# A change to a kernel

A Trainium2 kernel in Tile. Each change is traced through the code before it is run; then its result is given, and at the end why.

## The inputs

From the reference program:

~~~python
D_MODEL = 2048
BATCH = 1
SEQ = 256
DEPTH = 2
DEC_BATCH = 1
DEC_SEQ = 32
PAST_LEN = 256
CHUNK = 64
Q_BLOCK = 128
N_MIXERS = 2
N_RG = (DEPTH + 1) // 2
N_ATTN = DEPTH // 2
D_RNN = D_MODEL
RG_BLOCKS = 16
RG_BLK = D_RNN // RG_BLOCKS
RG_CONV_W = 4
RG_C = 8.0
N_HEADS = 8
HEAD_DIM = D_MODEL // (2 * N_HEADS)
D_ATT = 2 * N_HEADS * HEAD_DIM
D_FF = 5632
FFN_CONV_W = 3
EPS = 1e-6
NEG_INF = -1e30
kernel_name = "hybrid_rglru_diffattn_convffn_stream_step"
_drawn_inputs = setup_inputs
def setup_inputs(seed: int = 0) -> dict:
    key = jax.random.key(seed)
    ks = jax.random.split(key, 32)
    f32 = jnp.float32
    nrm = lambda k, shape, s: jax.random.normal(k, shape, f32) * s
    u_lam = jax.random.uniform(ks[13], (N_RG, D_RNN), f32, minval=0.9, maxval=0.999)
    return {
        "x_prompt": nrm(ks[0], (BATCH, SEQ, D_MODEL), 1.0),
        "x_sample": nrm(ks[1], (DEC_BATCH, DEC_SEQ, D_MODEL), 1.0),
        "state_rglru_conv": nrm(ks[2], (N_RG, DEC_BATCH, RG_CONV_W - 1, D_RNN), 1.0),
        "state_rglru_h": nrm(ks[3], (N_RG, DEC_BATCH, D_RNN), 0.5),
        "cache_attn_k": nrm(ks[4], (N_ATTN, DEC_BATCH, PAST_LEN, 2 * N_HEADS, HEAD_DIM), 1.0),
        "cache_attn_v": nrm(ks[5], (N_ATTN, DEC_BATCH, PAST_LEN, N_HEADS, 2 * HEAD_DIM), 1.0),
        "state_ffn_conv": nrm(ks[6], (DEPTH, DEC_BATCH, FFN_CONV_W - 1, 2 * D_FF), 1.0),
        "rg_norm": 1.0 + nrm(ks[7], (N_RG, D_MODEL), 0.02),
        "rg_w_in": nrm(ks[8], (N_RG, D_MODEL, 2 * D_RNN), D_MODEL ** -0.5),
        "rg_conv_w": nrm(ks[9], (N_RG, RG_CONV_W, D_RNN), RG_CONV_W ** -0.5),
        "rg_conv_b": nrm(ks[10], (N_RG, D_RNN), 0.01),
        "rg_gate_w": nrm(ks[11], (N_RG, RG_BLOCKS, RG_BLK, 2 * RG_BLK), RG_BLK ** -0.5),
        "rg_gate_b": nrm(ks[12], (N_RG, RG_BLOCKS, 2 * RG_BLK), 0.01),
        "rg_log_lambda": jnp.log(u_lam) - jnp.log1p(-u_lam),
        "rg_w_out": nrm(ks[14], (N_RG, D_RNN, D_MODEL), D_RNN ** -0.5),
        "at_norm": 1.0 + nrm(ks[15], (N_ATTN, D_MODEL), 0.02),
        "at_w_qkv": nrm(ks[16], (N_ATTN, D_MODEL, 3 * D_ATT), D_MODEL ** -0.5),
        "at_lambda": nrm(ks[17], (N_ATTN, 4, HEAD_DIM), 0.1),
        "at_subln": 1.0 + nrm(ks[18], (N_ATTN, 2 * HEAD_DIM), 0.02),
        "at_w_out": nrm(ks[19], (N_ATTN, D_ATT, D_MODEL), D_ATT ** -0.5),
        "ffn_norm": 1.0 + nrm(ks[20], (DEPTH, D_MODEL), 0.02),
        "ffn_w_up": nrm(ks[21], (DEPTH, D_MODEL, 2 * D_FF), D_MODEL ** -0.5),
        "ffn_conv_w": nrm(ks[22], (DEPTH, FFN_CONV_W, 2 * D_FF), FFN_CONV_W ** -0.5),
        "ffn_conv_b": nrm(ks[23], (DEPTH, 2 * D_FF), 0.01),
        "ffn_w_down": nrm(ks[24], (DEPTH, D_FF, D_MODEL), D_FF ** -0.5),
        "final_norm": 1.0 + nrm(ks[25], (D_MODEL,), 0.02),
    }
def setup_inputs(seed=0):
    import zlib
    import numpy as np
    out = dict(_drawn_inputs(seed))
    spreads = {}
    factors = {'rg_gate_b': 8.0,
     'at_norm': 2.732,
     'at_subln': 5.736,
     'ffn_conv_b': 4.666,
     'final_norm': 2.722}
    for name, (base, spread) in spreads.items():
        noise = np.random.default_rng([zlib.crc32(name.encode()), seed]).standard_normal(out[name].shape)
        drawn = base * np.exp(spread * noise) if base else spread * noise
        out[name] = __import__('jax').numpy.asarray(drawn.astype(out[name].dtype))
    for name, factor in factors.items():
        out[name] = (out[name] * factor).astype(out[name].dtype)
    return out
~~~

## The kernel

This version passes the check below.

~~~python
import math
from contextlib import ExitStack
import numpy as np
import concourse.bacc as bacc
import concourse.bass as bass
import concourse.tile as tile
from concourse import bass_utils, mybir
from concourse.masks import make_identity
F32 = mybir.dt.float32
F32R = mybir.dt.float32r
I32 = mybir.dt.int32
AF = mybir.ActivationFunctionType
OP = mybir.AluOpType
AX = mybir.AxisListType
P = 128
D = 2048
NS, NP = 32, 256
T = NS + NP
KC = D // P
DFF = 5632
NF = DFF // P
HALF = NF // 2
NH = 8
EPS = 1e-6
NEG = -1e30
LAM0 = 0.8 - 0.6 * math.exp(-0.3 * 1)
SCALE = 128.0 ** -0.5
REC_W = 296
REC_N = 292
REC_P = 36
UP_W = 292
UP_N = 290
UP_P = 34
RG_COLS = {}
FF_COLS = {}
def _cols(table, parts):
    off = 0
    for name, n in parts:
        table[name] = (off, n)
        off += n
    return off
N_RG = _cols(RG_COLS, [("norm", KC), ("cw", 4 * KC), ("cb", KC), ("gb", 2 * KC), ("ll", KC),
                       ("h0", KC), ("hist", 3 * KC), ("an", KC), ("sub", 2), ("fin", KC)])
N_FF = _cols(FF_COLS, [("n0", KC), ("n1", KC)]
             + [(f"{k}{l}", n * 2 * NF) for l in range(2) for k, n in (("w", 3), ("b", 1), ("h", 2))])
class Stream:
    def __init__(self):
        self.units = []
        self.pending = []
        self.done = set()
        self.seq = 0
    def at(self, due, fn):
        self.pending.append((due, self.seq, fn))
        self.seq += 1
    def chain(self, base, *stages):
        if stages:
            lag, fn = stages[0]
            def run():
                fn()
                self.chain(base, *stages[1:])
            self.at(base + lag, run)
    def run_due(self, now):
        while True:
            ready = [e for e in self.pending if e[0] <= now]
            if not ready:
                return
            e = min(ready, key=lambda a: (a[0], a[1]))
            self.pending.remove(e)
            e[2]()
    def force(self, keys):
        while any(k not in self.done for k in keys):
            e = min(self.pending, key=lambda a: (a[0], a[1]))
            self.pending.remove(e)
            e[2]()
def trunk(ctx, tc, d, prefetch=5, ahead=3):
    nc = tc.nc
    S = Stream()
    const = ctx.enter_context(tc.tile_pool(name="const", bufs=1))
    main = ctx.enter_context(tc.tile_pool(name="main", bufs=1))
    wpool = ctx.enter_context(tc.tile_pool(name="wpool", bufs=4))
    com = ctx.enter_context(tc.tile_pool(name="com", bufs=2))
    pacc = ctx.enter_context(tc.tile_pool(name="pacc", bufs=4, space=bass.MemoryType.PSUM))
    psS = ctx.enter_context(tc.tile_pool(name="psS", bufs=1, space=bass.MemoryType.PSUM))
    psA = ctx.enter_context(tc.tile_pool(name="psA", bufs=2, space=bass.MemoryType.PSUM))
    xx = [main.tile([P, 2 * T], F32, tag=f"x{c}", name=f"x{c}") for c in range(KC // 2)]
    x = [xx[c // 2][:, (c % 2) * T:(c % 2 + 1) * T] for c in range(KC)]
    xh = [main.tile([P, T], F32R, tag=f"xh{c}", name=f"xh{c}") for c in range(KC)]
    xl = [main.tile([P, T], F32R, tag=f"xl{c}", name=f"xl{c}") for c in range(KC)]
    Hh = [main.tile([P, T], F32R, tag=f"Hh{c}", name=f"Hh{c}") for c in range(KC)]
    Hl = [main.tile([P, T], F32R, tag=f"Hl{c}", name=f"Hl{c}") for c in range(KC)]
    crg = const.tile([P, N_RG], F32, tag="crg", name="crg")
    cff = const.tile([P, N_FF], F32, tag="cff", name="cff")
    ones = const.tile([P, P], F32, tag="ones", name="ones")
    ident = const.tile([P, P], F32, tag="ident", name="ident")
    lam = const.tile([P, 4], F32, tag="lam", name="lam")
    spc = const.tile([P, 5, KC], F32, tag="spc", name="spc")
    subc = const.tile([P, 2], F32, tag="subc", name="subc")
    st_conv = const.tile([P, KC, 2, 3], F32, tag="st_conv", name="st_conv")
    st_h = const.tile([P, KC, 2], F32, tag="st_h", name="st_h")
    st_ff = const.tile([P, 2 * NF, 2, 2], F32, tag="st_ff", name="st_ff")
    def rg(name, i, n=1):
        o = RG_COLS[name][0] + i
        return crg[:, o:o + n]
    def ff(name, i, n=1):
        o = FF_COLS[name][0] + i
        return cff[:, o:o + n]
    def r32(t):
        return t.bitcast(F32)
    def split(hi, lo, src):
        nc.scalar.activation(hi, src, AF.Copy)
        nc.vector.tensor_sub(lo, src, r32(hi))
    def norm_hi(c, gcol):
        nc.scalar.activation(xh[c], x[c], AF.Copy, scale=gcol)
    def norm_lo(c, gcol, key):
        nc.vector.scalar_tensor_tensor(xl[c], x[c], gcol, r32(xh[c]), op0=OP.mult, op1=OP.subtract)
        S.done.add((key, c))
    acc_box = {}
    def norm_sq(c, odd=False):
        sq = com.tile([P, T], F32, tag="sq", name="sq", bufs=4)
        nc.scalar.activation(sq, x[c], AF.Square)
        if c == 0:
            acc_box["a"] = com.tile([P, T], F32, tag="ssq", name="ssq", bufs=1)
            nc.gpsimd.tensor_copy(acc_box["a"], sq)
        elif odd:
            if c == 1:
                acc_box["b"] = rgp.tile([P, T], F32, tag="t", name="ssq1", bufs=4)
                nc.vector.tensor_copy(acc_box["b"], sq)
            else:
                nc.vector.tensor_add(acc_box["b"], acc_box["b"], sq)
        elif c == KC - 1:
            acc_box["b"] = sq
        else:
            nc.gpsimd.tensor_add(acc_box["a"], acc_box["a"], sq)
    def rsqrt_steps(total, n, tag):
        v = com.tile([P, T], F32, tag="nv", name="nv", bufs=1)
        z = com.tile([P, T], F32, tag="nz", name="nz", bufs=1)
        y = com.tile([P, T], F32, tag=tag, name=tag, bufs=1)
        def guess():
            nc.vector.tensor_scalar(v, total, 1.0 / n, EPS, op0=OP.mult, op1=OP.add)
            nc.vector.tensor_scalar(y.bitcast(I32), v.bitcast(I32), -0.5, float(0x5F3759DF),
                                    op0=OP.mult, op1=OP.add)
        def cubic():
            nc.vector.tensor_mul(z, y, y)
            nc.vector.tensor_mul(z, z, v)
            nc.vector.scalar_tensor_tensor(z, z, -10.0 / 3.0, z, op0=OP.add, op1=OP.mult)
            nc.vector.scalar_tensor_tensor(y, z, 5.0, y, op0=OP.add, op1=OP.mult)
        def newton():
            nc.vector.tensor_mul(z, y, y)
            nc.vector.scalar_tensor_tensor(z, z, -0.5 * (3.0 / 8.0) ** 3, v, op0=OP.mult, op1=OP.mult)
            nc.vector.scalar_tensor_tensor(y, z, 1.5 * 3.0 / 8.0, y, op0=OP.add, op1=OP.mult)
        return y, guess, cubic, newton
    rb_box = {}
    def norm_row(key):
        ps = psA.tile([P, 512], F32, tag="A", name="ssq_ps")
        nc.tensor.matmul(ps[:, :T], ones, acc_box["a"], start=True, stop=False)
        nc.tensor.matmul(ps[:, :T], ones, acc_box["b"], start=False, stop=True)
        rb_box["r"], *steps = rsqrt_steps(ps[:, :T], D, "rb")
        for f in steps:
            f()
        S.done.add((key, "r"))
    def evac_scaled(dst, ps, key):
        S.force([(key, "r")])
        nc.vector.tensor_mul(dst, ps, rb_box["r"][:, :ps.shape[-1]])
    def tile_units(src, m, k0, cuts, hi, lo, need, done, bank=None):
        st = {"ps": None, "bank": bank}
        out = []
        n = sum(cuts)
        a = 0
        for w in cuts:
            ks = list(range(a, a + w))
            out.append(dict(src=src[m, :, (k0 + a) * P:(k0 + a + w) * P], ks=ks, hi=hi, lo=lo, st=st,
                            first=a == 0, last=a + w == n, need=[need(k) for k in ks], done=done,
                            pre=None))
            a += w
        return out
    def phase(tiles, group):
        out = []
        head, rest = tiles[:group], tiles[group:]
        for i in range(max(len(t) for t in head)):
            for t in head:
                if i < len(t):
                    out.append(t[i])
        for t in rest:
            out += t
        S.units += out
        return out
    def residual_done(m, gcol, key, final, late=0):
        def done(i, ps):
            def s1():
                nc.vector.tensor_add(x[m], x[m], ps[:, :T])
                if final is None:
                    return
                if final:
                    norm_sq(m)
                    nc.scalar.activation(x[m], x[m], AF.Copy, scale=gcol)
                    S.done.add((key, m))
                    return
                if late == 0:
                    s2()
                else:
                    S.at(i + 1 + late, s2)
            def s2():
                norm_hi(m, gcol)
                norm_sq(m)
                S.at(i + 2 + late, lambda: norm_lo(m, gcol, key))
            S.at(i + 1, s1)
            if final is not None and m == KC - 1:
                S.at(i + 3, lambda: norm_row(key))
        return done
    rgp_cm = tc.tile_pool(name="rgp", bufs=2)
    rgp = rgp_cm.__enter__()
    pools = {"rg": (rgp_cm, rgp)}
    recbuf = [rgp.tile([P, REC_W], F32, tag=f"rec{i}", name=f"rec{i}", bufs=1) for i in range(2)]
    lamb = rgp.tile([P, 4, P], F32, tag="lamb", name="lamb", bufs=1)
    rgs = {}
    gws = {}
    def gate_weights_load(n):
        raw = rgp.tile([P, 256], F32, tag="gwr", name="gwr")
        nc.sync.dma_start(raw, d["w_gate"][n])
        gws[n] = raw
    def gate_weights_split(n):
        hi = rgp.tile([P, 256], F32R, tag="gwh", name="gwh")
        lo = rgp.tile([P, 256], F32R, tag="gwl", name="gwl")
        split(hi, lo, gws[n])
        gws[n] = (hi, lo)
    def rec_done(n):
        def done(i, ps):
            buf = recbuf[n % 2]
            e = rgs[n] = {}
            k = n % 2
            def s1():
                gate_weights_load(n)
                nc.gpsimd.tensor_copy(buf[:, 0:3], rg("hist", 3 * n, 3))
                S.force([("n0", "r")])
                rb = rb_box["r"]
                nc.vector.tensor_mul(buf[:, 3:35], ps[:, 0:NS], rb[:, 0:NS])
                nc.vector.tensor_mul(buf[:, 39:295], ps[:, NS:T], rb[:, NS:T])
                e["xc"] = rgp.tile([P, REC_N], F32, tag="xc", name="xc", bufs=4)
                nc.scalar.activation(e["xc"], buf[:, 0:REC_N], AF.Identity,
                                     scale=rg("cw", n), bias=rg("cb", n))
                nc.gpsimd.tensor_copy(st_conv[:, n, 0, :], buf[:, 292:295])
                nc.gpsimd.tensor_copy(st_conv[:, n, 1, :], buf[:, 32:35])
            def s2():
                for t in range(1, 4):
                    nc.vector.scalar_tensor_tensor(e["xc"], buf[:, t:t + REC_N], rg("cw", t * KC + n),
                                                   e["xc"], op0=OP.mult, op1=OP.add)
            def s3():
                e["h"] = rgp.tile([P, REC_N], F32R, tag="xch", name="xch")
                nc.scalar.activation(e["h"], e["xc"], AF.Copy)
                gate_weights_split(n)
            def s4():
                e["l"] = rgp.tile([P, REC_N], F32R, tag="xcl", name="xcl")
                nc.vector.tensor_sub(e["l"], e["xc"], r32(e["h"]))
            def s6():
                if k == 0:
                    gp = psS.tile([P, 2, 512], F32, tag="S", name="gate_ps")
                    e["gp"] = [gp[:, j, :REC_N] for j in range(2)]
                else:
                    e["gp"] = [psA.tile([P, 512], F32, tag="A", name="gate_ps")[:, :REC_N] for j in range(2)]
                wh, wl = gws[n]
                for j in range(2):
                    c0 = j * P
                    o = e["gp"][j]
                    nc.tensor.matmul(o, wh[:, c0:c0 + P], e["h"], start=True, stop=False)
                    nc.tensor.matmul(o, wh[:, c0:c0 + P], e["l"], start=False, stop=False)
                    nc.tensor.matmul(o, wl[:, c0:c0 + P], e["h"], start=False, stop=True)
            def s7():
                gp = e["gp"]
                r = rgp.tile([P, REC_N], F32, tag="r", name="r", bufs=2)
                e["i"] = rgp.tile([P, REC_N], F32, tag="ip", name="ip", bufs=4)
                nc.scalar.activation(r, gp[0], AF.Sigmoid, bias=rg("gb", 2 * n))
                nc.scalar.activation(e["i"], gp[1], AF.Sigmoid, bias=rg("gb", 2 * n + 1))
                e["t"] = rgp.tile([P, REC_N], F32, tag="t", name="t", bufs=4)
                nc.scalar.activation(e["t"], r, AF.Tanh, scale=spc[:, 0, n:n + 1])
                e["q"] = rgp.tile([P, REC_N], F32, tag="q", name="q", bufs=2)
                nc.scalar.activation(e["q"], e["t"], AF.Copy, bias=1.0)
                nc.gpsimd.tensor_mul(e["i"], e["i"], e["xc"])
            def s8():
                nc.vector.reciprocal(e["q"], e["q"])
                nc.gpsimd.tensor_mul(e["i"], e["i"], e["q"])
            def s9():
                e["a"] = rgp.tile([P, REC_N], F32, tag="a", name="a", bufs=4)
                nc.scalar.activation(e["a"], e["q"], AF.Copy, scale=2.0, bias=-1.0)
            w = (1, 2, 1, 1)[n] if n < 4 else 0
            stages = [(1, s1), (2, s2), (3, s3), (4, s4)]
            stages += [(t + w, f) for t, f in ((6, s6), (7, s7), (8, s8), (9, s9))]
            if k == 1:
                def s10():
                    for q in (n - 1, n):
                        u = rgs[q]
                        nc.scalar.activation(u["t"], u["t"], AF.Sqrt, scale=4.0)
                        nc.gpsimd.tensor_mul(u["i"], u["i"], u["t"])
                def s11(q):
                    def f():
                        u = rgs[q]
                        u["hs"] = rgp.tile([P, T], F32, tag="hs", name="hs", bufs=4)
                        nc.vector.tensor_tensor_scan(u["hs"][:, 0:NS], u["a"][:, 0:NS], u["i"][:, 0:NS],
                                                     rg("h0", q), op0=OP.mult, op1=OP.add)
                        nc.vector.tensor_tensor_scan(u["hs"][:, NS:T], u["a"][:, REC_P:REC_N],
                                                     u["i"][:, REC_P:REC_N], 0.0,
                                                     op0=OP.mult, op1=OP.add)
                        nc.gpsimd.tensor_copy(st_h[:, q, :], u["hs"][:, NS - 1:T:NP])
                        S.done.add(("hs", q))
                    return f
                stages += [(10 + w, s10), (11 + w, s11(n - 1)), (12 + w, s11(n))]
            S.chain(i + (1 if n < 2 else 0), *stages)
        return done
    def gate_done(n):
        def done(i, ps):
            e = {}
            k = n % 2
            def s1():
                e["y"] = rgp.tile([P, T], F32, tag="y", name="y", bufs=4)
                evac_scaled(e["y"], ps[:, :T], "n0")
            def s2():
                nc.scalar.activation(e["y"], e["y"], AF.Gelu_apprx_tanh)
            def s3():
                nc.gpsimd.tensor_mul(e["y"], e["y"], rgs[n]["hs"])
            def s4():
                nc.scalar.activation(Hh[n], e["y"], AF.Copy)
            def s5():
                nc.vector.tensor_sub(Hl[n], e["y"], r32(Hh[n]))
                S.done.add(("H0", n))
            w = 0 if k else 2
            S.at(i + 1, s1)
            S.at(i + 2 + w, s2)
            due = [i + 3 + w]
            def poll():
                if ("hs", n) in S.done:
                    s3()
                    S.chain(due[0], (1, s4), (2, s5))
                else:
                    due[0] += 1
                    S.at(due[0], poll)
            S.at(due[0], poll)
        return done
    ffx = {}
    def up_done(l, half, j, branch, pair):
        def done(i, ps):
            f = branch * NF + half * HALF + j
            key = f"n{2 * l + 1}"
            def s1():
                buf = pair.setdefault(("buf", branch), ffx["buf"][ffx["n"] % 3])
                ffx["n"] += 1
                nc.gpsimd.tensor_copy(buf[:, 0:2], ff(f"h{l}", 2 * f, 2))
                S.force([(key, "r")])
                rb = rb_box["r"]
                nc.vector.tensor_mul(buf[:, 2:34], ps[:, 0:NS], rb[:, 0:NS])
                nc.vector.tensor_mul(buf[:, 36:292], ps[:, NS:T], rb[:, NS:T])
                c = pair[branch] = ffx["pool"].tile([P, UP_N], F32, tag=f"c{branch}", name="c")
                nc.scalar.activation(c, buf[:, 0:UP_N], AF.Identity,
                                     scale=ff(f"w{l}", f), bias=ff(f"b{l}", f))
                nc.gpsimd.tensor_copy(st_ff[:, f, 0, :], buf[:, 290:292])
                nc.gpsimd.tensor_copy(st_ff[:, f, 1, :], buf[:, 32:34])
            def s2():
                c, buf = pair[branch], pair[("buf", branch)]
                for t in range(1, 3):
                    nc.vector.scalar_tensor_tensor(c, buf[:, t:t + UP_N], ff(f"w{l}", t * 2 * NF + f), c,
                                                   op0=OP.mult, op1=OP.add)
            def s3():
                nc.scalar.activation(pair[0], pair[0], AF.Gelu_apprx_tanh)
            def s3b():
                h = pair["h"] = ffx["pool"].tile([P, T], F32, tag="h", name="h")
                g, u = pair[0], pair[1]
                nc.vector.tensor_mul(h[:, 0:NS], g[:, 0:NS], u[:, 0:NS])
                nc.vector.tensor_mul(h[:, NS:T], g[:, UP_P:UP_N], u[:, UP_P:UP_N])
                nc.scalar.activation(ffx["h"][j], h, AF.Copy)
            def s4():
                nc.vector.tensor_sub(ffx["l"][j], pair["h"], r32(ffx["h"][j]))
                S.done.add((("up", l, half), j))
            if branch == 0:
                S.chain(i, (1, s1), (2, s2), (3, s3))
            else:
                S.chain(i, (1, s1), (2, s2), (3, s3b), (4, s4))
        return done
    at = {}
    def head_cache_load(h):
        p = at["pool"]
        kr = p.tile([P, 2, NP], F32, tag="kr", name="kr", bufs=1)
        vr = p.tile([P, 2, NP], F32, tag="vr", name="vr", bufs=1)
        nc.sync.dma_start(kr, d["cache_k"][h])
        nc.sync.dma_start(vr, d["cache_v"][h])
        at[("cr", h)] = (kr, vr)
    def head_cache_split(h, nm):
        p = at["pool"]
        w = T if nm == "k" else NP
        hi = p.tile([P, 2, w], F32R, tag=f"c{nm}h", name="ch", bufs=1)
        lo = p.tile([P, 2, w], F32R, tag=f"c{nm}l", name="cl", bufs=1)
        split(hi[:, :, 0:NP], lo[:, :, 0:NP], at[("cr", h)][nm == "v"])
        at[("c" + nm, h)] = (hi, lo)
    def qk_done(h, which, j):
        def done(i, ps):
            e = {}
            def s1():
                if which == "q" and j == 0:
                    head_cache_load(h)
                p = at["pool"]
                e["f"] = p.tile([P, T], F32, tag="qkf", name="qkf", bufs=3)
                evac_scaled(e["f"], ps[:, :T], "n2")
                e["h"] = p.tile([P, T], F32R, tag=f"{which}h{j}", name="qkh", bufs=1)
                nc.scalar.activation(e["h"], e["f"], AF.Copy)
            def s2():
                p = at["pool"]
                e["l"] = p.tile([P, T], F32R, tag=f"{which}l{j}", name="qkl", bufs=1)
                nc.vector.tensor_sub(e["l"], e["f"], r32(e["h"]))
                at[(which, h, j)] = (e["h"], e["l"])
                if which == "k":
                    ckh, ckl = at[("ck", h)]
                    nc.scalar.activation(ckh[:, j, NP:T], e["f"][:, 0:NS], AF.Copy)
                    nc.vector.tensor_sub(ckl[:, j, NP:T], e["f"][:, 0:NS], r32(ckh)[:, j, NP:T])
                if which == "q" and j == 1:
                    head_cache_split(h, "k")
            S.chain(i, (1, s1), (2, s2))
            if which == "k":
                S.at(i + 3, lambda: nc.sync.dma_start(d["o_k"][2 * h + j], e["f"]))
                if j == 1:
                    lags = (5, 6, 8, 11, 12) if h < NH - 1 else (4, 5, 6, 8, 9)
                    S.chain(i, *[(t, lambda f=f: f(h)) for t, f in
                                 zip(lags, (scores, softmax, combine, probs_t, probs_lo))])
                    S.at(i + 3, lambda: head_cache_split(h, "v"))
        return done
    def mm3(o, a, b, start=True, stop=True):
        (ah, al), (bh, bl) = a, b
        nc.tensor.matmul(o, ah, bh, start=start, stop=False)
        nc.tensor.matmul(o, ah, bl, start=False, stop=False)
        nc.tensor.matmul(o, al, bh, start=False, stop=stop)
    def cut(pair, *sl):
        return tuple(t[sl] for t in pair)
    def scores(h):
        al = slice(None)
        sp = psS.tile([P, 2, 512], F32, tag="S", name="sc_ps")
        at[("sp", h)] = sp
        at[("ss", h)] = []
        for j in range(2):
            q, k = at[("q", h, j)], at[("k", h, j)]
            mm3(sp[:, j, 0:128], cut(q, al, slice(32, 160)), cut(k, al, slice(32, 160)))
            mm3(sp[:, j, 128:384], cut(q, al, slice(160, 288)), cut(k, al, slice(32, 288)))
            ss = psA.tile([P, 512], F32, tag="A", name="ss_ps")
            ck = cut(at[("ck", h)], al, j)
            mm3(ss[:, 0:T], cut(q, al, slice(0, 128)), ck)
            at[("ss", h)].append(ss)
        nc.vector.memset(sp[0:64, :, 64:128], NEG)
        nc.vector.memset(sp[0:64, :, 320:384], NEG)
    def softmax(h):
        p = at["pool"]
        sp, ss = at[("sp", h)], at[("ss", h)]
        mx = p.tile([P, 6], F32, tag="mx", name="mx")
        sm = p.tile([P, 6], F32, tag="sm", name="sm")
        mxs = p.tile([P, 2], F32, tag="mxs", name="mxs")
        sms = p.tile([P, 2], F32, tag="sms", name="sms")
        nc.vector.tensor_reduce(mx[:, 0:2], sp[:, :, 0:128], axis=AX.X, op=OP.max)
        nc.vector.tensor_reduce(mx[:, 2:4], sp[:, :, 128:384], axis=AX.X, op=OP.max)
        nc.vector.tensor_scalar(mx[:, 0:4], mx[:, 0:4], -SCALE, None, op0=OP.mult)
        for j in range(2):
            nc.vector.tensor_reduce(mxs[0:NS, j:j + 1], ss[j][0:NS, 0:T], axis=AX.X, op=OP.max)
        nc.vector.tensor_scalar(mxs[0:NS], mxs[0:NS], -SCALE, None, op0=OP.mult)
        pp = p.tile([P, 2, 384], F32, tag="pp", name="pp", bufs=1)
        pps = p.tile([P, 2, T], F32, tag="pps", name="pps", bufs=1)
        for b, (lo, hi) in enumerate(((0, 128), (128, 384))):
            for j in range(2):
                c = 2 * b + j
                nc.scalar.activation(pp[:, j, lo:hi], sp[:, j, lo:hi], AF.Exp, scale=SCALE,
                                     bias=mx[:, c:c + 1], accum_out=sm[:, c:c + 1])
        for j in range(2):
            nc.scalar.activation(pps[0:NS, j, :], ss[j][0:NS, 0:T], AF.Exp, scale=SCALE,
                                 bias=mxs[0:NS, j:j + 1], accum_out=sms[0:NS, j:j + 1])
        at[("p", h)] = (pp, pps, sm, sms)
    def combine(h):
        pp, pps, sm, sms = at[("p", h)]
        nc.vector.reciprocal(sm[:, 0:4], sm[:, 0:4])
        nc.vector.reciprocal(sms[0:NS], sms[0:NS])
        for c in (1, 3):
            nc.vector.tensor_scalar(sm[:, c:c + 1], sm[:, c:c + 1], lam[:, 3:4], None, op0=OP.mult)
        nc.vector.tensor_scalar(sms[0:NS, 1:2], sms[0:NS, 1:2], lam[0:NS, 3:4], None, op0=OP.mult)
        for b, (lo, hi) in enumerate(((0, 128), (128, 384))):
            nc.vector.tensor_scalar(pp[:, 0, lo:hi], pp[:, 0, lo:hi], sm[:, 2 * b:2 * b + 1], None,
                                    op0=OP.mult)
            nc.vector.scalar_tensor_tensor(pp[:, 0, lo:hi], pp[:, 1, lo:hi], sm[:, 2 * b + 1:2 * b + 2],
                                           pp[:, 0, lo:hi], op0=OP.mult, op1=OP.add)
        nc.vector.tensor_scalar(pps[0:NS, 0, :], pps[0:NS, 0, :], sms[0:NS, 0:1], None, op0=OP.mult)
        nc.vector.scalar_tensor_tensor(pps[0:NS, 0, :], pps[0:NS, 1, :], sms[0:NS, 1:2],
                                       pps[0:NS, 0, :], op0=OP.mult, op1=OP.add)
    def probs_t(h):
        p = at["pool"]
        pp, pps = at[("p", h)][:2]
        tp = psA.tile([P, 512], F32, tag="A", name="pt_ps")
        for b in range(2):
            nc.tensor.transpose(tp[:, 32 * b:32 * b + 32], pps[0:NS, 0, 128 * b:128 * b + 128],
                                ident[0:NS, 0:NS])
        for b in range(3):
            nc.tensor.transpose(tp[:, 64 + 128 * b:192 + 128 * b], pp[:, 0, 128 * b:128 * b + 128], ident)
        nc.tensor.transpose(tp[0:NS, 448:480], pps[0:NS, 0, 256:288], ident[0:NS, 0:NS])
        hi = p.tile([P, 384], F32R, tag="pth", name="pth", bufs=1)
        lo = p.tile([P, 384], F32R, tag="ptl", name="ptl", bufs=1)
        sm = p.tile([P, 3, 2, NS], F32R, tag="pts", name="pts", bufs=1)
        two = tp[:, 0:64].rearrange("p (b t) -> p b t", b=2)
        nc.scalar.activation(hi, tp[:, 64:448], AF.Copy)
        nc.scalar.activation(sm[:, 0:2, 0, :], two, AF.Copy)
        nc.scalar.activation(sm[0:NS, 2, 0, :], tp[0:NS, 448:480], AF.Copy)
        at[("pt", h)] = (hi, lo, sm, two, tp)
    def probs_lo(h):
        hi, lo, sm, two, tp = at[("pt", h)]
        nc.vector.tensor_sub(lo, tp[:, 64:448], r32(hi))
        nc.vector.tensor_sub(sm[:, 0:2, 1, :], two, r32(sm)[:, 0:2, 0, :])
        nc.vector.tensor_sub(sm[0:NS, 2, 1, :], tp[0:NS, 448:480], r32(sm)[0:NS, 2, 0, :])
        S.done.add(("pt", h))
    def v_done(h, e_):
        def done(i, ps):
            def s1():
                f = at["pool"].tile([P, T], F32, tag="vf", name="vf")
                evac_scaled(f, ps[:, :T], "n2")
                at[("vf", h, e_)] = f
            def s2():
                p = at["pool"]
                tp = psS.tile([P, 2, 512], F32, tag="S", name="vt_ps")
                for z in range(2):
                    f = at[("vf", h, z)]
                    nc.tensor.transpose(tp[:, 0, 128 * z:128 * z + 128], f[:, 32:160], ident)
                    nc.tensor.transpose(tp[:, 0, 256 + 128 * z:384 + 128 * z], f[:, 160:288], ident)
                    nc.tensor.transpose(tp[0:NS, 1, 128 * z:128 * z + 128], f[:, 0:32], ident)
                vh, vl = (p.tile([P, 512], F32R, tag="vp" + z, name="vp", bufs=1) for z in "hl")
                sh, sl = (p.tile([P, 256], F32R, tag="vs" + z, name="vs", bufs=1) for z in "hl")
                nc.scalar.activation(vh, tp[:, 0, :], AF.Copy)
                nc.scalar.activation(sh[0:NS], tp[0:NS, 1, 0:256], AF.Copy)
                nc.vector.tensor_sub(vl, tp[:, 0, :], r32(vh))
                nc.vector.tensor_sub(sl[0:NS], tp[0:NS, 1, 0:256], r32(sh)[0:NS])
                at[("v", h)] = (vh, vl)
                at[("vs", h)] = (sh, sl)
            S.at(i + 1, s1)
            S.at(i + 3, lambda: nc.sync.dma_start(d["o_v"][2 * h + e_], at[("vf", h, e_)]))
            if e_ == 1:
                lags = (4, 9, 11) if h < NH - 1 else (2, 6, 7)
                S.chain(i, (lags[0], s2), (lags[1], lambda: av(h)), (lags[2], lambda: subln(h, i + lags[2])))
        return done
    def av(h):
        S.force([("pt", h)])
        p = at["pool"]
        pt = at[("pt", h)][:2]
        sm = at[("pt", h)][2]
        cv = at[("cv", h)]
        al = slice(None)
        at[("o", h)] = []
        sqs = []
        for e_ in range(2):
            c = slice(128 * e_, 128 * e_ + 128)
            o = psA.tile([P, 512], F32, tag="A", name="o_ps")
            v0 = cut(at[("v", h)], al, slice(128 * e_, 128 * e_ + 128))
            v1 = cut(at[("v", h)], al, slice(256 + 128 * e_, 384 + 128 * e_))
            vs = cut(at[("vs", h)], slice(0, NS), c)
            for b, (vh, vl) in enumerate((cut(cv, al, 0, c), cut(cv, al, 1, c), vs)):
                k = NS if b == 2 else P
                one = (vl, sm[0:k, b, 0, :], o[:, 0:32])
                both = (vh, sm[0:k, b].rearrange("p z t -> p (z t)"), o[:, 0:64])
                for n, (w, m, out) in enumerate((both, one) if b == 0 else (one, both)):
                    nc.tensor.matmul(out, w, m, start=b + n == 0, stop=b + n == 3)
            mm3(o[:, 64:320], v0, cut(pt, al, slice(0, 256)), stop=False)
            mm3(o[:, 192:320], v1, cut(pt, al, slice(256, 384)), start=False)
            os_ = p.tile([P, T], F32, tag="os", name="os")
            nc.scalar.activation(os_, o[:, 32:320], AF.Copy)
            nc.vector.tensor_add(os_[:, 0:NS], os_[:, 0:NS], o[:, 0:NS])
            at[("o", h)].append(os_)
        for e_ in range(2):
            sq = p.tile([P, T], F32, tag="osq", name="osq")
            nc.scalar.activation(sq, at[("o", h)][e_], AF.Square)
            sqs.append(sq)
        nc.gpsimd.tensor_add(sqs[0], sqs[0], sqs[1])
        at[("osq", h)] = sqs[0]
    def subln(h, now):
        ps = psA.tile([P, 512], F32, tag="A", name="osq_ps")
        nc.tensor.matmul(ps[:, :T], ones, at[("osq", h)], start=True, stop=True)
        r, *steps = rsqrt_steps(ps[:, :T], 256, "ro")
        def out():
            for e_ in range(2):
                nc.vector.scalar_tensor_tensor(at[("o", h)][e_], at[("o", h)][e_], subc[:, e_:e_ + 1], r,
                                               op0=OP.mult, op1=OP.mult)
                nc.scalar.activation(Hh[2 * h + e_], at[("o", h)][e_], AF.Copy)
        def out_lo():
            for e_ in range(2):
                c = 2 * h + e_
                nc.vector.tensor_sub(Hl[c], at[("o", h)][e_], r32(Hh[c]))
                S.done.add(("H1", c))
        steps += [out, out_lo]
        steps[0]()
        lags = (1, 2, 4, 5) if h < NH - 1 else (1, 2, 3, 4)
        S.chain(now, *zip(lags, steps[1:]))
    def need_of(key):
        return lambda k: (key, k)
    order = [("r", 0), ("r", 1), ("g", 0), ("g", 1), ("r", 2), ("r", 3)]
    for n in range(4, KC, 2):
        order += [("r", n), ("r", n + 1), ("g", n - 2), ("g", n - 1)]
    order += [("g", KC - 2), ("g", KC - 1)]
    tiles = [tile_units(d["w_in"], n + (KC if w == "r" else 0), 0, [8, 8] if n >= 2 else [2, 2, 4, 8],
                        xh, xl, need_of("n0"), rec_done(n) if w == "r" else gate_done(n))
             for w, n in order]
    phase(tiles, 4)
    def open_pool(name, old):
        def f():
            if old:
                cm = pools.pop(old)[0]
                cm.__exit__(None, None, None)
            cm = tc.tile_pool(name=name, bufs=2)
            pools[name] = (cm, cm.__enter__())
        return f
    phase([tile_units(d["w_rg_out"], m, 0, [8, 8], Hh, Hl, need_of("H0"),
                      residual_done(m, ff("n0", m), "n1", False)) for m in range(KC)], 4)
    def ffn(l, nkey_next, gnext, final, old):
        name = f"ffn{l}"
        def begin():
            open_pool(name, old)()
            p = pools[name][1]
            ffx["pool"] = p
            ffx["n"] = 0
            ffx["h"] = Hh + [p.tile([P, T], F32R, tag=f"Hh{c}", name="Hhx", bufs=1) for c in range(KC, HALF)]
            ffx["l"] = Hl + [p.tile([P, T], F32R, tag=f"Hl{c}", name="Hlx", bufs=1) for c in range(KC, HALF)]
            ffx["buf"] = [p.tile([P, UP_W], F32, tag=f"up{c}", name=f"up{c}", bufs=1) for c in range(3)]
            for b in ffx["buf"]:
                nc.gpsimd.memset(b[:, 34:36], 0.0)
        for half in range(2):
            tiles = []
            for j in range(HALF):
                pair = {}
                for br in range(2):
                    m = br * NF + half * HALF + j
                    tiles.append(tile_units(d[f"w_up{l}"], m, 0, [8, 8], xh, xl, need_of(f"n{2 * l + 1}"),
                                            up_done(l, half, j, br, pair)))
            us = phase(tiles, 4 if half == 0 else 1)
            if half == 0:
                us[0]["pre"] = begin
            hi, lo = LazyList(ffx, "h"), LazyList(ffx, "l")
            phase([tile_units(d[f"w_dn{l}"], m, half * HALF, [8, 7, 7], hi, lo, need_of(("up", l, half)),
                              residual_done(m, gnext(m), nkey_next, None if half == 0 else final))
                   for m in range(KC)], 4)
    class LazyList:
        def __init__(self, box, key):
            self.box, self.key = box, key
        def __getitem__(self, i):
            return self.box[self.key][i]
    ffn(0, "n2", lambda m: rg("an", m), False, "rg")
    def attn_begin():
        nc.scalar.dma_start(d["o_ffn0"], st_ff.rearrange("p f s r -> p (f s r)"))
        open_pool("attn", "ffn0")()
        at["pool"] = pools["attn"][1]
    tiles = []
    for h in range(NH):
        for w, base in (("q", 0), ("k", KC)):
            for j in range(2):
                tiles.append(tile_units(d["w_qkv"], base + 2 * h + j, 0, [8, 8], xh, xl, need_of("n2"),
                                        qk_done(h, w, j)))
        for e_ in range(2):
            tiles.append(tile_units(d["w_qkv"], 2 * KC + 2 * h + e_, 0, [8, 8], xh, xl, need_of("n2"),
                                    v_done(h, e_)))
    ua = phase(tiles, 4)
    ua[0]["pre"] = attn_begin
    phase([tile_units(d["w_at_out"], m, 0, [8, 4, 4] if m < 6 else [4, 4, 8] if m < 8 else [8, 8],
                      Hh, Hl, need_of("H1"),
                      residual_done(m, ff("n1", m), "n3", False, 5 + m if m < 6 else 0),
                      m - 4 if m in (4, 5) else None)
           for m in range(KC)], 6)
    ffn(1, "n4", lambda m: rg("fin", m), True, "attn")
    S.at(len(S.units) - 3 * KC + 8,
         lambda: nc.sync.dma_start(d["o_ffn1"], st_ff.rearrange("p f s r -> p (f s r)")))
    units = S.units
    def load(u, raw=None):
        n = len(u["ks"]) * P
        u["raw"] = raw or wpool.tile([P, 1024], F32, tag="wr", name="wr", bufs=4)
        nc.sync.dma_start(u["raw"][:, :n], u["src"])
    def cut_hi(u):
        n = len(u["ks"]) * P
        u["wh"] = wpool.tile([P, 1024], F32R, tag="wh", name="wh")
        nc.scalar.activation(u["wh"][:, :n], u["raw"][:, :n], AF.Copy)
    def cut_lo(u):
        n = len(u["ks"]) * P
        u["wl"] = wpool.tile([P, 1024], F32R, tag="wl", name="wl")
        nc.vector.tensor_sub(u["wl"][:, :n], u["raw"][:, :n], r32(u["wh"])[:, :n])
    def cutw(u):
        cut_hi(u)
        cut_lo(u)
    nc.vector.memset(ones, 1.0)
    for b in recbuf:
        nc.gpsimd.memset(b, 0.0)
    def load_x(a, b):
        for c in range(a, b):
            nc.sync.dma_start(x[c], d["x"][c // 2][:, (c % 2) * T:(c % 2 + 1) * T])
    def split_x(a, b):
        for c in range(a, b):
            norm_hi(c, rg("norm", c))
            norm_lo(c, rg("norm", c), "n0")
    def square_x(a, b):
        for c in range(a, b):
            norm_sq(c, odd=c % 2 == 1)
    def coef():
        l = rg("ll", 0, KC)
        o, e, s, s2, q = (spc[:, i, :] for i in range(5))
        nc.scalar.activation(e, l, AF.Abs)
        nc.scalar.activation(e, e, AF.Exp, scale=-1.0)
        nc.gpsimd.tensor_scalar(s, e, 2.0, None, op0=OP.add)
        nc.vector.reciprocal(s, s)
        nc.gpsimd.tensor_mul(s, s, e)
        nc.gpsimd.tensor_mul(s2, s, s)
        nc.gpsimd.memset(q, 1.0 / 17)
        for k in range(7, -1, -1):
            nc.gpsimd.tensor_mul(q, q, s2)
            nc.gpsimd.tensor_scalar(q, q, 1.0 / (2 * k + 1), None, op0=OP.add)
        nc.gpsimd.tensor_mul(q, q, s)
        nc.gpsimd.tensor_scalar(q, q, 8.0, None, op0=OP.mult)
        nc.gpsimd.tensor_scalar(o, l, -4.0, 0.0, op0=OP.mult, op1=OP.max)
        nc.gpsimd.tensor_add(o, o, q)
    nc.sync.dma_start(crg, d["p_rg"])
    for i in range(12):
        tag = "hs" if i < 4 else "y"
        load(units[i], rgp.tile([P, T], F32, tag=tag, name="w0", bufs=4) if i < 8 else None)
        if i in (0, 4, 8):
            load_x(i // 2, max(i, 2))
    load_x(8, KC)
    make_identity(nc, ident)
    cutw(units[0])
    split_x(0, 2)
    for u in units[1:4]:
        cutw(u)
    coef()
    def side_loads():
        nc.sync.dma_start(cff, d["p_ff"])
        nc.sync.dma_start(lamb, d["p_lam"].partition_broadcast(P))
    def lam_setup():
        pr = lamb[:, 0:4:2, :]
        nc.vector.tensor_mul(pr, lamb[:, 0:4:2, :], lamb[:, 1:4:2, :])
        nc.vector.tensor_reduce(lam[:, 0:2], pr, axis=AX.X, op=OP.add)
        nc.scalar.activation(lam[:, 0:2], lam[:, 0:2], AF.Exp)
        nc.vector.tensor_sub(lam[:, 2:3], lam[:, 1:2], lam[:, 0:1])
        nc.vector.tensor_scalar(lam[:, 3:4], lam[:, 2:3], -LAM0, None, op0=OP.add)
        nc.vector.tensor_scalar(subc, rg("sub", 0, 2), 1.0 - LAM0, None, op0=OP.mult)
    for t, c, n in ((1, 2, 2), (3, 4, 2), (5, 6, 2), (7, 8, 4), (8, 12, 4)):
        S.at(t, lambda c=c, n=n: split_x(c, c + n))
    for t, c, n in ((9, 0, 4), (10, 4, 4), (11, 8, 4), (12, 12, 4)):
        S.at(t, lambda c=c, n=n: square_x(c, c + n))
    S.at(14, lambda: norm_row("n0"))
    S.at(24, side_loads)
    S.at(40, lam_setup)
    def rg_states():
        nc.scalar.dma_start(d["o_conv"], st_conv.rearrange("p c s r -> p (c s r)"))
        nc.scalar.dma_start(d["o_h"], st_h.rearrange("p c s -> p (c s)"))
    S.at(72 + 14, rg_states)
    spare = {}
    dma_ptr, cut_ptr = 12, 4
    for i, u in enumerate(units):
        while dma_ptr < len(units) and dma_ptr <= i + prefetch:
            load(units[dma_ptr])
            dma_ptr += 1
        cuts = units[cut_ptr:i + ahead + 1]
        cut_ptr += len(cuts)
        for c in cuts:
            cut_hi(c)
        S.run_due(i)
        for c in cuts:
            cut_lo(c)
        if u["pre"]:
            u["pre"]()
        S.force(u["need"])
        if u["first"]:
            bank = u["st"]["bank"]
            if bank is None:
                u["st"]["ps"] = pacc.tile([P, 512], F32, tag="acc", name="acc")
            else:
                if bank == 0:
                    spare["ps"] = psS.tile([P, 2, 512], F32, tag="S", name="spare")
                u["st"]["ps"] = spare["ps"][:, bank, :]
        ps = u["st"]["ps"]
        nk = len(u["ks"])
        for z, k in enumerate(u["ks"]):
            o = ps[:, :T]
            wh, wl = u["wh"][:, z * P:(z + 1) * P], u["wl"][:, z * P:(z + 1) * P]
            h, lo = u["hi"][k], u["lo"][k]
            nc.tensor.matmul(o, wh, h, start=u["first"] and z == 0, stop=False)
            nc.tensor.matmul(o, wh, lo, start=False, stop=False)
            nc.tensor.matmul(o, wl, h, start=False, stop=u["last"] and z == nk - 1)
        if u["last"]:
            u["done"](i, ps)
    S.run_due(10 ** 9)
    rb = rb_box["r"]
    for c in range(KC):
        eng = nc.gpsimd if c in (1, 4, 7, 10, 13) else nc.vector
        eng.tensor_mul(x[c], x[c], rb)
        if c < 2:
            nc.sync.dma_start(d["y"][0][:, c * T:(c + 1) * T], x[c])
        elif c % 2:
            nc.sync.dma_start(d["y"][c // 2], xx[c // 2])
    for cm, _ in list(pools.values())[::-1]:
        cm.__exit__(None, None, None)
def build(arrays, outs):
    nc = bacc.Bacc("TRN2", target_bir_lowering=False, num_devices=1)
    d = {}
    for k, a in arrays.items():
        d[k] = nc.dram_tensor(k, a.shape, mybir.dt.from_np(a.dtype), kind="ExternalInput").ap()
    for k, s in outs.items():
        d[k] = nc.dram_tensor(k, s, F32, kind="ExternalOutput").ap()
    with tile.TileContext(nc) as tc, ExitStack() as ctx:
        with tc.manual_schedule():
            trunk(ctx, tc, d)
    nc.finalize()
    return nc
def vec(a):
    a = a.reshape(-1, a.shape[-1] // P, P)
    return a.transpose(2, 0, 1).reshape(P, -1)
def rows(a):
    a = a.reshape(a.shape[0], -1, P)
    return a.transpose(2, 1, 0).reshape(P, -1)
def weight(a):
    k, m = a.shape
    return np.ascontiguousarray(
        a.reshape(k // P, P, m // P, P).transpose(2, 1, 0, 3)).reshape(m // P, P, k)
def kernel(x_prompt, x_sample, state_rglru_conv, state_rglru_h, cache_attn_k, cache_attn_v,
           state_ffn_conv, rg_norm, rg_w_in, rg_conv_w, rg_conv_b, rg_gate_w, rg_gate_b,
           rg_log_lambda, rg_w_out, at_norm, at_w_qkv, at_lambda, at_subln, at_w_out,
           ffn_norm, ffn_w_up, ffn_conv_w, ffn_conv_b, ffn_w_down, final_norm):
    g = {k: np.asarray(v) for k, v in locals().items()}
    a = {}
    xt = np.concatenate([g["x_sample"][0], g["x_prompt"][0]], axis=0)
    a["x"] = np.ascontiguousarray(xt.T.reshape(KC // 2, 2, P, T).transpose(0, 2, 1, 3)).reshape(KC // 2, P, 2 * T)
    a["p_rg"] = np.ascontiguousarray(np.concatenate([
        vec(g["rg_norm"]), vec(g["rg_conv_w"][0]), vec(g["rg_conv_b"]),
        rows(g["rg_gate_b"][0].reshape(KC, 2, P).transpose(1, 0, 2).reshape(2, D)),
        vec(g["rg_log_lambda"]), vec(g["state_rglru_h"][0]), rows(g["state_rglru_conv"][0, 0]),
        vec(g["at_norm"]), vec(g["at_subln"]), vec(g["final_norm"][None])], axis=1))
    parts = [vec(g["ffn_norm"][0:1]), vec(g["ffn_norm"][1:2])]
    for l in range(2):
        parts += [vec(g["ffn_conv_w"][l]), vec(g["ffn_conv_b"][l:l + 1]), rows(g["state_ffn_conv"][l, 0])]
    a["p_ff"] = np.ascontiguousarray(np.concatenate(parts, axis=1))
    a["p_lam"] = np.ascontiguousarray(g["at_lambda"][0])
    a["w_gate"] = np.ascontiguousarray(g["rg_gate_w"][0])
    a["w_in"] = weight(g["rg_w_in"][0])
    a["w_rg_out"] = weight(g["rg_w_out"][0])
    a["w_qkv"] = weight(g["at_w_qkv"][0])
    a["w_at_out"] = weight(g["at_w_out"][0])
    for l in range(2):
        a[f"w_up{l}"] = weight(g["ffn_w_up"][l])
        a[f"w_dn{l}"] = weight(g["ffn_w_down"][l])
    a["cache_k"] = np.ascontiguousarray(
        g["cache_attn_k"][0, 0].reshape(NP, NH, 2, P).transpose(1, 3, 2, 0))
    a["cache_v"] = np.ascontiguousarray(
        g["cache_attn_v"][0, 0].reshape(2, P, NH, 256).transpose(2, 1, 0, 3))
    outs = {"y": (KC // 2, P, 2 * T), "o_conv": (P, KC * 6), "o_h": (P, KC * 2), "o_k": (2 * NH, P, T),
            "o_v": (2 * NH, P, T), "o_ffn0": (P, 8 * NF), "o_ffn1": (P, 8 * NF)}
    nc = build(a, outs)
    res = bass_utils.run_bass_kernel_spmd(nc, [a], core_ids=[0]).results[0]
    r = {k: np.asarray(res[k]) for k in outs}
    y = r["y"].reshape(KC // 2, P, 2, T).transpose(0, 2, 1, 3).reshape(D, T).T
    conv = r["o_conv"].reshape(P, KC, 2, 3).transpose(2, 3, 1, 0).reshape(2, 1, 1, 3, D)
    hst = r["o_h"].reshape(P, KC, 2).transpose(2, 1, 0).reshape(2, 1, 1, D)
    k = r["o_k"].reshape(D, T).T
    v = r["o_v"].reshape(D, T).T
    fc = np.stack([r[f"o_ffn{l}"].reshape(P, 2 * NF, 2, 2).transpose(2, 3, 1, 0).reshape(2, 2, 2 * DFF)
                   for l in range(2)])
    c = np.ascontiguousarray
    return (c(y[NS:][None]), c(y[:NS][None]),
            c(conv[0]), c(hst[1]), c(k[NS:].reshape(1, 1, NP, 2 * NH, P)),
            c(v[NS:].reshape(1, 1, NP, NH, 256)), c(fc[:, 0][:, None]),
            c(conv[1]), c(hst[0]), c(k[:NS].reshape(1, 1, NS, 2 * NH, P)),
            c(v[:NS].reshape(1, 1, NS, NH, 256)), c(fc[:, 1][:, None]))
~~~

## The check

Each version is built for the chip and then run in the instruction-level simulator with its race detector on. The run must end, and the outputs must be finite and agree with the reference within bounds. A version can fail by a data race, a semaphore race, a deadlock, NaN or inf, wrong values, a read of memory that it has not written, or a refusal by the build. The simulator fills memory that was never written with NaN and refuses most reads of bytes that still belong to an earlier tile. Tile gives a tile its slot at its first write; tiles of one tag take their slots in the order in which the code first writes them, while other ready work may be reordered; a deadlock over slots is found when the kernel is built.

## Change 1, to the kernel above

~~~diff
--- before.py
+++ after.py
@@ -383,11 +383,14 @@
         at[("cr", h)] = (kr, vr)
     def head_cache_split(h, nm):
         p = at["pool"]
-        w = T if nm == "k" else NP
-        hi = p.tile([P, 2, w], F32R, tag=f"c{nm}h", name="ch", bufs=1)
-        lo = p.tile([P, 2, w], F32R, tag=f"c{nm}l", name="cl", bufs=1)
-        split(hi[:, :, 0:NP], lo[:, :, 0:NP], at[("cr", h)][nm == "v"])
-        at[("c" + nm, h)] = (hi, lo)
+        if nm == "v":
+            cv = at[("cv", h)] = p.tile([P, 2, 2, NP], F32R, tag="cv", name="cv", bufs=1)
+            split(cv[:, :, 0, :], cv[:, :, 1, :], at[("cr", h)][1])
+            return
+        hi = p.tile([P, 2, T], F32R, tag="ckh", name="ch", bufs=1)
+        lo = p.tile([P, 2, T], F32R, tag="ckl", name="cl", bufs=1)
+        split(hi[:, :, 0:NP], lo[:, :, 0:NP], at[("cr", h)][0])
+        at[("ck", h)] = (hi, lo)
     def qk_done(h, which, j):
         def done(i, ps):
             e = {}
@@ -492,7 +495,7 @@
         nc.tensor.transpose(tp[0:NS, 448:480], pps[0:NS, 0, 256:288], ident[0:NS, 0:NS])
         hi = p.tile([P, 384], F32R, tag="pth", name="pth", bufs=1)
         lo = p.tile([P, 384], F32R, tag="ptl", name="ptl", bufs=1)
-        sm = p.tile([P, 3, 2, NS], F32R, tag="pts", name="pts", bufs=1)
+        sm = at["pts"]
         two = tp[:, 0:64].rearrange("p (b t) -> p b t", b=2)
         nc.scalar.activation(hi, tp[:, 64:448], AF.Copy)
         nc.scalar.activation(sm[:, 0:2, 0, :], two, AF.Copy)
@@ -519,13 +522,13 @@
                     nc.tensor.transpose(tp[:, 0, 256 + 128 * z:384 + 128 * z], f[:, 160:288], ident)
                     nc.tensor.transpose(tp[0:NS, 1, 128 * z:128 * z + 128], f[:, 0:32], ident)
                 vh, vl = (p.tile([P, 512], F32R, tag="vp" + z, name="vp", bufs=1) for z in "hl")
-                sh, sl = (p.tile([P, 256], F32R, tag="vs" + z, name="vs", bufs=1) for z in "hl")
+                vs = p.tile([P, 512], F32R, tag="vs", name="vs", bufs=1)
                 nc.scalar.activation(vh, tp[:, 0, :], AF.Copy)
-                nc.scalar.activation(sh[0:NS], tp[0:NS, 1, 0:256], AF.Copy)
+                nc.scalar.activation(vs[0:NS, 0:256], tp[0:NS, 1, 0:256], AF.Copy)
                 nc.vector.tensor_sub(vl, tp[:, 0, :], r32(vh))
-                nc.vector.tensor_sub(sl[0:NS], tp[0:NS, 1, 0:256], r32(sh)[0:NS])
+                nc.vector.tensor_sub(vs[0:NS, 256:512], tp[0:NS, 1, 0:256], r32(vs)[0:NS, 0:256])
                 at[("v", h)] = (vh, vl)
-                at[("vs", h)] = (sh, sl)
+                at[("vs", h)] = vs
             S.at(i + 1, s1)
             S.at(i + 3, lambda: nc.sync.dma_start(d["o_v"][2 * h + e_], at[("vf", h, e_)]))
             if e_ == 1:
@@ -541,20 +544,29 @@
         al = slice(None)
         at[("o", h)] = []
         sqs = []
+        if h < NH - 1:
+            sp = psS.tile([P, 2, 512], F32, tag="S", name="os_ps")[:, 0, :]
+        else:
+            sp = psA.tile([P, 512], F32, tag="A", name="os_ps")
+        for b in range(3):
+            k = NS if b == 2 else P
+            w = sm[0:k, b:b + 2].rearrange("p b z t -> p (b z t)")
+            m = at[("vs", h)][0:k] if b == 2 else cv[:, b].rearrange("p z e -> p (z e)")
+            nc.tensor.matmul(sp, w, m, start=b == 0, stop=b == 2)
+        half = p.tile([P, 256], F32, tag="osh", name="osh", bufs=1)
+        nc.scalar.activation(half[0:64], sp[0:64, 256:512], AF.Copy)
+        nc.vector.tensor_add(half[0:64], half[0:64], sp[0:64, 0:256])
+        os_ps = []
         for e_ in range(2):
-            c = slice(128 * e_, 128 * e_ + 128)
             o = psA.tile([P, 512], F32, tag="A", name="o_ps")
             v0 = cut(at[("v", h)], al, slice(128 * e_, 128 * e_ + 128))
             v1 = cut(at[("v", h)], al, slice(256 + 128 * e_, 384 + 128 * e_))
-            vs = cut(at[("vs", h)], slice(0, NS), c)
-            for b, (vh, vl) in enumerate((cut(cv, al, 0, c), cut(cv, al, 1, c), vs)):
-                k = NS if b == 2 else P
-                one = (vl, sm[0:k, b, 0, :], o[:, 0:32])
-                both = (vh, sm[0:k, b].rearrange("p z t -> p (z t)"), o[:, 0:64])
-                for n, (w, m, out) in enumerate((both, one) if b == 0 else (one, both)):
-                    nc.tensor.matmul(out, w, m, start=b + n == 0, stop=b + n == 3)
             mm3(o[:, 64:320], v0, cut(pt, al, slice(0, 256)), stop=False)
             mm3(o[:, 192:320], v1, cut(pt, al, slice(256, 384)), start=False)
+            os_ps.append(o)
+        for e_ in range(2):
+            o = os_ps[e_]
+            nc.tensor.transpose(o[:, 0:64], half[0:64, 128 * e_:128 * e_ + 128], ident[0:64, 0:64])
             os_ = p.tile([P, T], F32, tag="os", name="os")
             nc.scalar.activation(os_, o[:, 32:320], AF.Copy)
             nc.vector.tensor_add(os_[:, 0:NS], os_[:, 0:NS], o[:, 0:NS])
@@ -640,6 +652,8 @@
         nc.scalar.dma_start(d["o_ffn0"], st_ff.rearrange("p f s r -> p (f s r)"))
         open_pool("attn", "ffn0")()
         at["pool"] = pools["attn"][1]
+        at["pts"] = at["pool"].tile([P, 4, 2, NS], F32R, tag="pts", name="pts", bufs=1)
+        nc.gpsimd.memset(r32(at["pts"])[:, 2:4], 0.0)
     tiles = []
     for h in range(NH):
         for w, base in (("q", 0), ("k", KC)):
~~~

### Trace

1. Hunks.
- `head_cache_split`: the V cache becomes one tile `cv` [P,2,2,NP] F32R, tag "cv", hi at `[:, :, 0, :]`, lo at `[:, :, 1, :]`. K is unchanged.
- `probs_t`: `sm` is the persistent `at["pts"]`.
- `v_done.s2`: `sh`, `sl` merge into `vs` [P,512], tag "vs".
- `av`: new PSUM `sp` (tag "S" for h<7, tag "A" for h=7), three matmuls with the probabilities stationary, new SBUF `half` (tag "osh"), both `o` banks written first, then a transpose into `o[:, 0:64]`.
- `attn_begin`: `pts` [P,4,2,32] F32R, and `nc.gpsimd.memset(r32(at["pts"])[:, 2:4], 0.0)`.

2. `cv`. The source `vr` is [P,2,256], and both destinations are [P,2,256] with a block step of 512. `cv[:, b]` flattened "(z e)" is 512 contiguous columns, hi then lo, all written by `split` at i_k1+3, before `av`. Bytes are 4096 per partition, as with the two earlier tiles. Closed.

3. `vs`. Rows 0:32 are written in columns 0:256 and 256:512. The read is `at[("vs", h)][0:k]` with k=32 at b=2, so only written rows are read.

4. Stationary operand `sm[0:k, b:b + 2]`, 128 columns. Are all bytes written?
- b=0: blocks 0,1, rows 0:128, written by `sm[:, 0:2, 0, :]` and `sm[:, 0:2, 1, :]`.
- b=1: blocks 1,2, rows 0:128. Block 2 rows 0:32 come from `probs_t` and `probs_lo`, rows 32:128 from the memset.
- b=2: blocks 2,3, rows 0:32. Block 3 comes from the memset.
`S.force([("pt", h)])` puts the writers first in code order. Head h+1's `probs_t` runs at base+7+11 plus 12, after `av(h)`. No unwritten read.

5. Values in `sp`. The output [128,512] fp32 is one bank. Rows 0:32 hold Σ_b p_hi·[v_hi|v_lo], rows 32:64 hold Σ_b p_lo·[v_hi|v_lo], and rows 64:128 mix block b+1 with values b; these are finite and never read. `start=b == 0` clears the bank's bits on all four quadrants, and b=1, b=2 accumulate. `half[0:64]` = `sp[0:64,256:512]` + `sp[0:64,0:256]`, so rows 0:32 = p_hi·v and rows 32:64 = p_lo·v. The add has one PSUM input and one SBUF input, both from partition 0, which is legal.

6. Transpose into `o[:, 0:64]`. The input is [64,128] fp32, the identity [64,64], the output [128,64]. Columns 0:32 = (p_hi·v)ᵀ and columns 32:64 = (p_lo·v)ᵀ. `os_` copies `o[:, 32:320]`, then `os_[:, 0:NS] += o[:, 0:NS]`, giving the sum in the sample columns and prompt columns 64:320 after them. Does the transpose damage the prompt sums? The Trainium skill, "PSUM — Partial Sum Buffer", states that a first-matmul flag clears bits, not data. The group on 64:320 ends with `stop` in the second `mm3` before the transpose is issued, and no matmul follows in that bank. The first `mm3` opens with `start=True`, so stale bits do not matter. The extra lo·lo term only adds accuracy.

7. Tag "A" slots, bufs=2, h<7. Let i be the index of the last unit of v1; k1 ends at i−4. So `scores` is at i+1, `softmax` i+2, `combine` and `s2` i+4, `probs_t` i+7, `probs_lo` i+8, `av` i+9, `subln` i+11, and the next `scores` i+13 (i+12 for h=6). At `av`, `pt_ps` has its last reader in `probs_lo`, already issued. `o` e0 and e1 take the two slots. Their readers need the transposes, which need `half`, which needs `sp` on tag "S". That slot was `vt_ps`, last read in `s2` at i+4. No cycle. The next `sc_ps` waits for the readers of `os_ps`, issued at i+9.

8. Tag "A", h=7. Lags: `scores` i, `softmax` i+1, `combine` and `s2` i+2, `probs_t` i+4, `probs_lo` i+5, `av` i+6. Three "A" tiles are written in `av`: `os_ps`, `o` e0, `o` e1. `os_ps` takes the slot free since `softmax`. `o` e0 takes the slot of `pt_ps` after `probs_lo`. `o` e1 needs the slot of `os_ps`, whose readers, the ScalarE copy and the VectorE add, are issued before it and depend only on the three earlier matmuls. No cycle there either.

9. Is "S" rightly avoided at h=7? The `w_at_out` phase interleaves six tiles: unit i+5 is m=4's first, which writes `spare`, tag "S", after `vt_ps` was read at i+2. `spare` is live until its residual adds, which need `H1` 14 and 15, so an "S" tile in `av(7)` would cycle; the branch takes "A" instead. For h=6, `av` at its i+9 precedes `scores(7)` at its i+12. Closed by `if h < NH - 1`.

10. First write of `pts`. It is the memset, issued in `attn_begin` just after the `ffn0` pool closes. Deferred `ffn0` work at that point: the last `residual_done` stages use `com`, `main`, `const` and `psA` only, so no later code touches the closed pool. GpSimd's neighbours are the `norm_sq` adds into `ssq`; the `norm_row` matmul waits on them, and the memset waits on older users of the closed pools, whose work is all issued. No cycle.

11. SBUF. Tag "pts" grows from 768 to 1024 bytes, and "osh" adds 1024: +1280 bytes per partition. Attention pool: kr, vr 4096; ckh, ckl 4608; cv 4096; qkf 3456; eight q/k halves 9216; pp 3072; pps 2304; pth, ptl 3072; pts 1024; vf 2304; vp 4096; vs 2048; os, osq 4608; osh 1024; small tiles a few hundred bytes. About 49,300 bytes. The `rgp` pool in the same place: rec 2368, lamb 2048, gw 6144, xc 4672, xch, xcl 4672, r 2336, ip 4672, t 4672, q 2336, a 4672, hs 4608, y 4608 = 47,808. The rest: main 92,160; wpool 49,152; com 10,368; const about 8,000 (crg 904, cff 4352, ones and ident 1024, st_ff 1408, others under 900). That is about 160,300, and with attention about 209,600 against roughly 212,992 usable. It fits by about 3 KiB, before padding.

12. Legality of the memset. It writes an F32 view of an F32R tile that a matmul reads as float32r. In the earlier code every float32r matmul operand is produced by an instruction whose output is F32R; `r32` appears only on reads. The new line is the first F32-typed write into such a tile. The Trainium skill, "DMA: Bandwidth & Descriptors", treats float32r as a distinct destination type that needs a cast, but whether the build refuses an F32 write feeding a float32r matmul the Trainium skill does not say. Zero has the same bits in both types. This stays open and cannot be decided from the printed lines.

13. Weighing. Reads are all covered, the values match the earlier sums, and the slot orders close for h=0, a middle head and h=7. No fault is certain. Possible ones: a build refusal over the F32 memset into `pts` (step 12), and SBUF space (step 11). The riskiest new access is the b=1 and b=2 read of `pts` blocks 2 and 3, closed by `nc.gpsimd.memset(r32(at["pts"])[:, 2:4], 0.0)`. The forecast is a pass, with real doubt about the build.

Verdict before the run: it passes the check (chance of passing: 60 in 100).

### Result

The version passed the check.

## Why change 1 passed

A near version read memory that it had not written, or went out of bounds:

~~~text
RuntimeError: Attempt to read data for sbuf tensor pts_14266 (id: 1742) accessed memory that's potentially conflicting with
  - q_3090 (line 275, 
~~~

From that version to this one:

~~~diff
--- before.py
+++ after.py
@@ -496,5 +496,5 @@
         hi = p.tile([P, 384], F32R, tag="pth", name="pth", bufs=1)
         lo = p.tile([P, 384], F32R, tag="ptl", name="ptl", bufs=1)
-        sm = p.tile([P, 4, 2, NS], F32R, tag="pts", name="pts", bufs=1)
+        sm = at["pts"]
         two = tp[:, 0:64].rearrange("p (b t) -> p b t", b=2)
         nc.scalar.activation(hi, tp[:, 64:448], AF.Copy)
@@ -507,5 +507,4 @@
         nc.vector.tensor_sub(sm[:, 0:2, 1, :], two, r32(sm)[:, 0:2, 0, :])
         nc.vector.tensor_sub(sm[0:NS, 2, 1, :], tp[0:NS, 448:480], r32(sm)[0:NS, 2, 0, :])
-        nc.gpsimd.memset(r32(sm)[0:NS, 3], 0.0)
         S.done.add(("pt", h))
     def v_done(h, e_):
@@ -654,4 +653,6 @@
         open_pool("attn", "ffn0")()
         at["pool"] = pools["attn"][1]
+        at["pts"] = at["pool"].tile([P, 4, 2, NS], F32R, tag="pts", name="pts", bufs=1)
+        nc.gpsimd.memset(r32(at["pts"])[:, 2:4], 0.0)
     tiles = []
     for h in range(NH):
~~~

The riskiest place is the new stationary operand `w = sm[0:k, b:b + 2]`. At b=1, k is 128, so the matmul reads rows 32:128 of block 2, which `probs_t` and `probs_lo` never write; they write `sm[0:NS, 2, 0, :]` and `sm[0:NS, 2, 1, :]`. At b=2 it reads rows 0:32 of block 3. The line that keeps both defined is `nc.gpsimd.memset(r32(at["pts"])[:, 2:4], 0.0)`, on a tile that `sm = at["pts"]` keeps for all eight heads. These bytes feed only rows 64:128 of `sp`, which nothing reads.

The near version made a new `pts` tile per head and cleared only `r32(sm)[0:NS, 3]`, so rows 32:128 of block 2 had no writer under that name. Its message names a read of `pts_14266` conflicting with `q_3090`, likely the `q` tile of the closed `rgp` pool; the reader is likely the b=1 matmul. The deciding rule is the check's, shown by the message: most reads of bytes that still belong to an earlier tile are refused, even for a discarded result. The starting kernel read `sm[0:k, b]`, with k=32 at block 2, and never touched those rows.

The F32 memset into the F32R tile built; the chip is not run.

The trace in hindsight. Step 4 decided it, listing the block 2 and 3 bytes and their memset.

False: step 11, "crg 904" and "const about 8,000". `N_RG` is 242 columns, so `crg` takes 968, and the tiles give 968+4352+1024+16+320+8+384+128+1408 = 8,608. The rest becomes 92,160+49,152+10,368+8,608 = 160,288, close to the 160,300 used, so the finding stands.

False in part: step 4's lag of 11 for the next head's `probs_t` does not hold for head 7, whose lag is 8; that is still after `av(6)`, so the finding stands.

Step 11 rested on unpadded sizes and a rough usable limit. Steps 8 and 9 rested on which slot each tile takes, and the claimed cycle with tag "S" at h=7 is not run. The result settles both open doubts for the build: the space fits, and the F32 memset of step 12 is accepted.

To carry over. When a matmul operand is widened over a neighbouring block, as in `sm[0:k, b:b + 2]`, list every row and block it reads on each trip and find a writer under the same tile name, also for output rows that are discarded. A one-time memset covers later trips only if the tile is not allocated again.
